# Pipelining the per-head normalisation, handing the mixer output to the output projection in parts, and reordering that projection's contraction

A Trainium2 kernel in raw Bass, reviewed for correctness before it was run.

## The reference

~~~python
import jax, jax.numpy as jnp
from jax import lax
import numpy as np
D_MODEL = 1024
BATCH = 1
SEQ = 512
DEPTH = 2
DEC_BATCH = 8
DEC_SEQ = 1
PAST_LEN = 4096
PAGE_SIZE = 128
D_MIX = D_MODEL
POOL_WIDTH = D_MIX // 4
POOL_WINDOWS = (2, 4, 8, 16)
POOL_GROUPS = len(POOL_WINDOWS)
POOL_GROUP_DIM = POOL_WIDTH // POOL_GROUPS
POOL_STATE = max(POOL_WINDOWS) - 1
MLSTM_WIDTH = D_MIX // 2
MLSTM_HEADS = 4
MLSTM_HEAD_DIM = MLSTM_WIDTH // MLSTM_HEADS
MLSTM_CHUNK = 128
GMLP_WIDTH = D_MIX // 4
GMLP_GROUPS = 4
GMLP_GROUP_DIM = GMLP_WIDTH // GMLP_GROUPS
GMLP_CHUNK = 128
D_IN = POOL_WIDTH + 4 * MLSTM_WIDTH + 2 * MLSTM_HEADS + 2 * GMLP_WIDTH
D_FF = 2816
N_EXPERTS = 8
TOP_K = 2
D_FF_EXPERT = 1408
PLE_DIM = 256
N_DENSE = (DEPTH + 1) // 2
N_MOE = DEPTH // 2
RMS_EPS = 1e-6
kernel_name = "hybrid_pool_mlstm_gmlp_decoder_step"
def _rms_norm(x, w):
    xf = x.astype(jnp.float32)
    y = xf * lax.rsqrt(jnp.mean(xf * xf, axis=-1, keepdims=True) + RMS_EPS)
    return (y * w.astype(jnp.float32)).astype(x.dtype)
def _pool_mixer(u_prev, u, start_pos, pool_w, pool_scale):
    B, L, _ = u.shape
    n_prev = u_prev.shape[1]
    ext = jnp.concatenate([u_prev.astype(u.dtype), u], axis=1)
    L_ext = ext.shape[1]
    pos = start_pos - n_prev + jnp.arange(L_ext)
    ext_f = ext.astype(jnp.float32)
    cs = jnp.cumsum(ext_f, axis=1)
    outs = []
    for g, w in enumerate(POOL_WINDOWS):
        sl = slice(g * POOL_GROUP_DIM, (g + 1) * POOL_GROUP_DIM)
        csg = cs[..., sl]
        shifted = jnp.pad(csg, ((0, 0), (w, 0), (0, 0)))[:, :L_ext]
        cnt = jnp.minimum(w, pos + 1).astype(jnp.float32)
        outs.append((csg - shifted) / cnt[None, :, None] - ext_f[..., sl])
    pooled = jnp.stack(outs, axis=2)[:, n_prev:]
    y = jnp.einsum('blgc,gcd->blgd', pooled, pool_w.astype(jnp.float32)).reshape(B, L, POOL_WIDTH)
    y = y * pool_scale.astype(jnp.float32)
    return y.astype(u.dtype), ext[:, -POOL_STATE:]
def _mlstm_chunk(carry, xs):
    C, n, m = carry
    q, k, v, ig, lf = xs
    c = q.shape[1]
    b = jnp.cumsum(lf, axis=1)
    causal = jnp.tril(jnp.ones((c, c), dtype=bool))
    dmat = b[:, :, None, :] - b[:, None, :, :] + ig[:, None, :, :]
    dmat = jnp.where(causal[None, :, :, None], dmat, -jnp.inf)
    g = b + m[:, None, :]
    m_t = jnp.maximum(g, jnp.max(dmat, axis=2))
    wts = jnp.exp(dmat - m_t[:, :, None, :]) * jnp.einsum('bthd,bshd->btsh', q, k)
    inter = jnp.exp(g - m_t)
    num = inter[..., None] * jnp.einsum('bthk,bhkv->bthv', q, C) + jnp.einsum('btsh,bshv->bthv', wts, v)
    den = inter * jnp.einsum('bthk,bhk->bth', q, n) + jnp.sum(wts, axis=2)
    h = num / jnp.maximum(jnp.abs(den), jnp.exp(-m_t))[..., None]
    m_new = m_t[:, -1]
    decay = jnp.exp(b[:, -1] + m - m_new)
    w_s = jnp.exp(b[:, -1:] - b + ig - m_new[:, None])
    C_new = decay[..., None, None] * C + jnp.einsum('bsh,bshk,bshv->bhkv', w_s, k, v)
    n_new = decay[..., None] * n + jnp.einsum('bsh,bshk->bhk', w_s, k)
    return (C_new, n_new, m_new), h
def _mlstm(q, k, v, ig, lf, C, n, m):
    B, L, H, Dh = q.shape
    c = MLSTM_CHUNK if L % MLSTM_CHUNK == 0 else L
    nc = L // c
    def to_chunks(a):
        return jnp.moveaxis(a.reshape((B, nc, c) + a.shape[2:]), 1, 0)
    (C, n, m), h = lax.scan(_mlstm_chunk, (C, n, m), tuple(to_chunks(a) for a in (q, k, v, ig, lf)))
    h = jnp.moveaxis(h, 0, 1).reshape(B, L, H, Dh)
    return h, C, n, m
def _gmlp(u, v, norm_w, ws, bs):
    B, L, _ = u.shape
    vn = _rms_norm(v.reshape(B, L, GMLP_GROUPS, GMLP_GROUP_DIM), norm_w.reshape(GMLP_GROUPS, GMLP_GROUP_DIM))
    c = min(GMLP_CHUNK, L)
    vc = vn.reshape(B, L // c, c, GMLP_GROUPS, GMLP_GROUP_DIM)
    wm = jnp.tril(ws[:, :c, :c])
    mixed = jnp.einsum('gts,bnsgd->bntgd', wm, vc) + bs[:, :c].T[None, None, :, :, None]
    y = u.reshape(B, L // c, c, GMLP_GROUPS, GMLP_GROUP_DIM) * mixed
    return y.reshape(B, L, GMLP_WIDTH).astype(u.dtype), vn.reshape(B, L, GMLP_WIDTH)
def _swiglu(h, wg, wu, wd):
    return (jax.nn.silu(h @ wg) * (h @ wu)) @ wd
def _moe(h, router_w, router_b, wg, wu, wd):
    logits = (h @ router_w).astype(jnp.float32) + router_b.astype(jnp.float32)
    probs = jax.nn.softmax(logits, axis=-1)
    top_p, top_i = lax.top_k(probs, TOP_K)
    top_p = top_p / jnp.sum(top_p, axis=-1, keepdims=True)
    gates = jnp.sum(jax.nn.one_hot(top_i, N_EXPERTS, dtype=jnp.float32) * top_p[..., None], axis=-2)
    y = jnp.zeros(h.shape, jnp.float32)
    for e in range(N_EXPERTS):
        y = y + gates[..., e:e + 1] * _swiglu(h, wg[e], wu[e], wd[e]).astype(jnp.float32)
    return y.astype(h.dtype)
def _mixer(h, i, W, pool_prev, C, n, m, start_pos):
    B, L, _ = h.shape
    z = h @ W['w_in'][i]
    sizes = [POOL_WIDTH, MLSTM_WIDTH, MLSTM_WIDTH, MLSTM_WIDTH, MLSTM_WIDTH,
             MLSTM_HEADS, MLSTM_HEADS, GMLP_WIDTH, GMLP_WIDTH]
    cuts = [int(s) for s in np.cumsum(sizes)[:-1]]
    u_pool, q, k, v, o, ig, fg, gu, gv = jnp.split(z, cuts, axis=-1)
    y_pool, pool_new = _pool_mixer(pool_prev, u_pool, start_pos, W['pool_w'][i], W['pool_scale'][i])
    f32 = jnp.float32
    shp = (B, L, MLSTM_HEADS, MLSTM_HEAD_DIM)
    qh = q.astype(f32).reshape(shp)
    kh = k.astype(f32).reshape(shp) * (MLSTM_HEAD_DIM ** -0.5)
    vh = v.astype(f32).reshape(shp)
    ig_t = ig.astype(f32) + W['mlstm_b_i'][i].astype(f32)
    lf_t = jax.nn.log_sigmoid(fg.astype(f32) + W['mlstm_b_f'][i].astype(f32))
    hm, C_new, n_new, m_new = _mlstm(qh, kh, vh, ig_t, lf_t, C.astype(f32), n.astype(f32), m.astype(f32))
    hm = _rms_norm(hm, W['mlstm_norm_w'][i].reshape(MLSTM_HEADS, MLSTM_HEAD_DIM)).reshape(B, L, MLSTM_WIDTH)
    y_m = (jax.nn.sigmoid(o.astype(f32)) * hm).astype(h.dtype)
    y_g, gv_rows = _gmlp(gu, gv, W['gmlp_norm_w'][i], W['gmlp_ws'][i], W['gmlp_bs'][i])
    out = jnp.concatenate([y_pool, y_m, y_g], axis=-1) @ W['w_out'][i]
    return out, pool_new, C_new, n_new, m_new, gv_rows
def _trunk(x, p, pool_prev, C0, n0, m0, start_pos, W):
    pools, Cs, ns, ms, gvs = [], [], [], [], []
    for i in range(DEPTH):
        h = _rms_norm(x, W['norm_mix_pre'][i])
        mix, pool_new, C_new, n_new, m_new, gv_rows = _mixer(h, i, W, pool_prev[i], C0[i], n0[i], m0[i], start_pos)
        x = x + _rms_norm(mix, W['norm_mix_post'][i])
        h = _rms_norm(x, W['norm_ffn_pre'][i])
        if i % 2 == 0:
            j = i // 2
            f = _swiglu(h, W['ffn_w_gate'][j], W['ffn_w_up'][j], W['ffn_w_down'][j])
        else:
            j = i // 2
            f = _moe(h, W['moe_router_w'][j], W['moe_router_b'][j], W['moe_w_gate'][j], W['moe_w_up'][j], W['moe_w_down'][j])
        x = x + _rms_norm(f, W['norm_ffn_post'][i])
        gate = jax.nn.sigmoid(_rms_norm(x, W['norm_ple'][i]) @ W['ple_w_gate'][i])
        x = x + gate * (p[i].astype(x.dtype) @ W['ple_w_proj'][i])
        pools.append(pool_new); Cs.append(C_new); ns.append(n_new); ms.append(m_new); gvs.append(gv_rows)
    return x, jnp.stack(pools), jnp.stack(Cs), jnp.stack(ns), jnp.stack(ms), jnp.stack(gvs)
def setup_inputs(seed: int = 0) -> dict:
    key = jax.random.key(seed)
    ks = iter(jax.random.split(key, 64))
    nrm = lambda shape, s=1.0: jax.random.normal(next(ks), shape, jnp.float32) * s
    gain = lambda shape: 1.0 + nrm(shape, 0.1)
    H, Dh = MLSTM_HEADS, MLSTM_HEAD_DIM
    return {
        'x_prompt': nrm((BATCH, SEQ, D_MODEL)),
        'x_sample': nrm((DEC_BATCH, DEC_SEQ, D_MODEL)),
        'state_pool': nrm((DEPTH, DEC_BATCH, POOL_STATE, POOL_WIDTH)),
        'state_mlstm_C': nrm((DEPTH, DEC_BATCH, H, Dh, Dh), 0.1),
        'state_mlstm_n': nrm((DEPTH, DEC_BATCH, H, Dh), 0.3),
        'state_mlstm_m': nrm((DEPTH, DEC_BATCH, H), 0.5),
        'p_prompt': nrm((DEPTH, BATCH, SEQ, PLE_DIM)),
        'p_sample': nrm((DEPTH, DEC_BATCH, DEC_SEQ, PLE_DIM)),
        'norm_mix_pre': gain((DEPTH, D_MODEL)),
        'norm_mix_post': gain((DEPTH, D_MODEL)),
        'norm_ffn_pre': gain((DEPTH, D_MODEL)),
        'norm_ffn_post': gain((DEPTH, D_MODEL)),
        'norm_ple': gain((DEPTH, D_MODEL)),
        'w_in': nrm((DEPTH, D_MODEL, D_IN), D_MODEL ** -0.5),
        'pool_w': nrm((DEPTH, POOL_GROUPS, POOL_GROUP_DIM, POOL_GROUP_DIM), POOL_GROUP_DIM ** -0.5),
        'pool_scale': gain((DEPTH, POOL_WIDTH)),
        'mlstm_b_i': nrm((DEPTH, H), 0.1),
        'mlstm_b_f': jnp.linspace(3.0, 6.0, H, dtype=jnp.float32)[None, :] + nrm((DEPTH, H), 0.1),
        'mlstm_norm_w': gain((DEPTH, MLSTM_WIDTH)),
        'gmlp_norm_w': gain((DEPTH, GMLP_WIDTH)),
        'gmlp_ws': nrm((DEPTH, GMLP_GROUPS, GMLP_CHUNK, GMLP_CHUNK), 0.5 * GMLP_CHUNK ** -0.5),
        'gmlp_bs': 1.0 + nrm((DEPTH, GMLP_GROUPS, GMLP_CHUNK), 0.1),
        'w_out': nrm((DEPTH, D_MIX, D_MODEL), D_MIX ** -0.5),
        'ffn_w_gate': nrm((N_DENSE, D_MODEL, D_FF), D_MODEL ** -0.5),
        'ffn_w_up': nrm((N_DENSE, D_MODEL, D_FF), D_MODEL ** -0.5),
        'ffn_w_down': nrm((N_DENSE, D_FF, D_MODEL), D_FF ** -0.5),
        'moe_router_w': nrm((N_MOE, D_MODEL, N_EXPERTS), D_MODEL ** -0.5),
        'moe_router_b': nrm((N_MOE, N_EXPERTS), 0.01),
        'moe_w_gate': nrm((N_MOE, N_EXPERTS, D_MODEL, D_FF_EXPERT), D_MODEL ** -0.5),
        'moe_w_up': nrm((N_MOE, N_EXPERTS, D_MODEL, D_FF_EXPERT), D_MODEL ** -0.5),
        'moe_w_down': nrm((N_MOE, N_EXPERTS, D_FF_EXPERT, D_MODEL), D_FF_EXPERT ** -0.5),
        'ple_w_gate': nrm((DEPTH, D_MODEL, D_MODEL), D_MODEL ** -0.5),
        'ple_w_proj': nrm((DEPTH, PLE_DIM, D_MODEL), PLE_DIM ** -0.5),
    }
def reference(x_prompt, x_sample, state_pool, state_mlstm_C, state_mlstm_n, state_mlstm_m, p_prompt, p_sample,
              norm_mix_pre, norm_mix_post, norm_ffn_pre, norm_ffn_post, norm_ple, w_in, pool_w, pool_scale,
              mlstm_b_i, mlstm_b_f, mlstm_norm_w, gmlp_norm_w, gmlp_ws, gmlp_bs, w_out,
              ffn_w_gate, ffn_w_up, ffn_w_down, moe_router_w, moe_router_b, moe_w_gate, moe_w_up, moe_w_down,
              ple_w_gate, ple_w_proj):
    W = dict(norm_mix_pre=norm_mix_pre, norm_mix_post=norm_mix_post, norm_ffn_pre=norm_ffn_pre,
             norm_ffn_post=norm_ffn_post, norm_ple=norm_ple, w_in=w_in, pool_w=pool_w, pool_scale=pool_scale,
             mlstm_b_i=mlstm_b_i, mlstm_b_f=mlstm_b_f, mlstm_norm_w=mlstm_norm_w, gmlp_norm_w=gmlp_norm_w,
             gmlp_ws=gmlp_ws, gmlp_bs=gmlp_bs, w_out=w_out, ffn_w_gate=ffn_w_gate, ffn_w_up=ffn_w_up,
             ffn_w_down=ffn_w_down, moe_router_w=moe_router_w, moe_router_b=moe_router_b,
             moe_w_gate=moe_w_gate, moe_w_up=moe_w_up, moe_w_down=moe_w_down,
             ple_w_gate=ple_w_gate, ple_w_proj=ple_w_proj)
    H, Dh = MLSTM_HEADS, MLSTM_HEAD_DIM
    B = x_prompt.shape[0]
    pool0 = jnp.zeros((DEPTH, B, 0, POOL_WIDTH), x_prompt.dtype)
    C0 = jnp.zeros((DEPTH, B, H, Dh, Dh), jnp.float32)
    n0 = jnp.zeros((DEPTH, B, H, Dh), jnp.float32)
    m0 = jnp.zeros((DEPTH, B, H), jnp.float32)
    y_prompt, pool_p, C_p, n_p, m_p, _gv_p = _trunk(x_prompt, p_prompt, pool0, C0, n0, m0, 0, W)
    y_sample, pool_s, C_s, n_s, m_s, gv_s = _trunk(x_sample, p_sample, state_pool, state_mlstm_C,
                                                  state_mlstm_n, state_mlstm_m, PAST_LEN, W)
    return (y_prompt, y_sample, pool_p, C_p, n_p, m_p, pool_s, C_s, n_s, m_s, gv_s)
_drawn_inputs = setup_inputs
def setup_inputs(seed=0):
    import zlib
    import numpy as np
    out = dict(_drawn_inputs(seed))
    spreads = {}
    factors = {}
    for name, (base, spread) in spreads.items():
        noise = np.random.default_rng([zlib.crc32(name.encode()), seed]).standard_normal(out[name].shape)
        drawn = base * np.exp(spread * noise) if base else spread * noise
        out[name] = __import__('jax').numpy.asarray(drawn.astype(out[name].dtype))
    for name, factor in factors.items():
        out[name] = (out[name] * factor).astype(out[name].dtype)
    return out
~~~

## The kernel before

This version passed the check below.

Parts that the change does not touch are left out, as marked.

~~~python
import concourse.bass as bass
from concourse import mybir
from contextlib import ExitStack
f32 = mybir.dt.float32
f32r = mybir.dt.float32r
u32 = mybir.dt.uint32
ACT = mybir.ActivationFunctionType
ALU = mybir.AluOpType
AXX = mybir.AxisListType.X
P = 128
DEPTH, DM, SEQ, NB = 2, 1024, 512, 8
TOK = SEQ + NB
HALF = TOK // 2
DC = DM // P
TT = SEQ // P
H, DH = 4, 128
NE, FS = 8, 1408
FCH = FS // P
KMAX = FCH
EPS = 1e-6
QS = float(DH) ** -0.5
PLE = 256
WINDOWS = (2, 4, 8, 16)
PST = 15
D_IN = 2824
GATE_COL = 2304
GW = 36
Z_POOL, Z_Q, Z_K, Z_V, Z_O, Z_GU, Z_GV = 0, 2, 6, 10, 14, 18, 20
WIN_P, WOUT_P, GU_P, DOWN_P, PLE_P = 11, 4, 11, 4, 8
LN_EXP_SET = 6
P_AFTER = (4, 6)
CAP = 160
CAP2 = CAP - P
NMIN = 192
NSLOT = NE * CAP
SLICES = (2, NE)
def win_base(L):
    return 0 if L == 0 else ple_base(0) + PLE_P
def wout_base(L):
    return win_base(L) + WIN_P
def ffn_base(L):
    return wout_base(L) + WOUT_P
def ple_base(L):
    return ffn_base(L) + SLICES[L] * (GU_P + DOWN_P)
LAST_PAIR = ple_base(DEPTH - 1) + PLE_P - 1
MIX_PRE, MIX_POST, FFN_PRE, FFN_POST, PLE_PRE = range(5)
R_F, R_IG, R_EM, R_G, R_M, R_A = range(6)
C_ID, C_BLK, C_TRI, C_ONE, C_MEAN, C_MEANH, C_INVW, C_RC, C_VAL = 0, 128, 256, 384, 385, 386, 387, 389, 421
NCONST = C_VAL + 5
def build(nc, A, O):
    ctx = ExitStack()
    with ctx:
        def sb(name, shape, dt=f32):
            return ctx.enter_context(nc.sbuf_tensor(name, shape, dt))
        def sem(name):
            return ctx.enter_context(nc.semaphore(name))
        x = sb("x", [P, DC, TOK])
        with nc.sbuf_tensor("z_before_xg", [P, 8 * TOK], f32), \
                nc.sbuf_tensor("xg", [P, DC, 2, CAP], f32r) as xg:
# ... lines 60 to 75 left out
        with nc.sbuf_tensor("h_hi", [P, DC, TOK], f32r) as h_hi, \
                nc.sbuf_tensor("h_lo", [P, DC, TOK], f32r) as h_lo:
            pass
        ra = sb("region_a", [P, 2 * DC * TOK])
        with nc.sbuf_tensor("gs", [P, FCH, 2, CAP], f32r) as gs:
            pass
        with nc.sbuf_tensor("htok", [P, 5, DM], f32) as htok:
            pass
        with nc.sbuf_tensor("rows", [H, 6, TOK], f32) as rows:
            pass
        with nc.sbuf_tensor("yrow", [P, 2, 2, DM], f32) as yrow, nc.sbuf_tensor("ctok", [P, 2, DM], f32) as ctok:
            pass
        with nc.sbuf_tensor("gu_hi", [P, FCH, TOK], f32r) as gu_hi, \
                nc.sbuf_tensor("gu_lo", [P, FCH, TOK], f32r) as gu_lo:
            pass
        y_hi = sb("y_hi", [P, DC, TOK], f32r)
        with nc.sbuf_tensor("gsq", [P, 2, TOK], f32) as gsq:
# ... lines 93 to 95 left out
        EXT = PST + SEQ
        with nc.sbuf_tensor("p_hi", [P, 2, TOK], f32r) as p_hi, \
                nc.sbuf_tensor("p_lo", [P, 2, TOK], f32r) as p_lo:
            pass
        rc = sb("region_c", [P, 2, 2, EXT])
        with nc.sbuf_tensor("wlo", [P, 4, KMAX * P], f32r) as wlo:
# ... lines 102 to 108 left out
        with nc.sbuf_tensor("ys1", [P, DM], f32) as ys1:
# ... lines 110 to 141 left out
        grow = sb("grow", [NE, TOK])
        def view(region, at, *shape):
            n = 1
            for s in shape:
# ... lines 146 to 170 left out
        vnt, a = view(ra, a, 2, TT, P)
        assert a <= a_nd + H * TOK
        gr, a = view(ra, a_nd + H * TOK, 2, TOK)
        Cb, a = view(rb, 0, 3, H, P)
        Ct, a = view(rb, a, H, P)
        vs, a = view(rb, a, H, P)
        us, a = view(rb, a, 2, P)
        nst, a = view(rb, a, P)
        nout, a = view(rb, a, P)
        assert a <= 2 * (FCH - DC) * TOK
        pst = Ct[:, :, :].rearrange("p a b -> p (a b)")[:, 0:256]
        gvo = Ct[:, :, :].rearrange("p a b -> p (a b)")[:, 256:512]
        hs1, hs2 = E[:, :, :].rearrange("p a b -> p (a b)"), W[:, :, :].rearrange("p a b -> p (a b)")
        ident = const[:, C_ID:C_ID + P]
        blk = const[:, C_BLK:C_BLK + P]
        tri = const[:, C_TRI:C_TRI + P]
        one = const[:, C_ONE:C_ONE + 1]
        def bcol(c):
            return const[:, c:c + 1].to_broadcast([P, P])
        def pick(k, n, m=P):
            return const[0:k, n:n + 1].to_broadcast([k, m])
        def two(ap):
            return ap.rearrange("p (a b) -> p a b", b=HALF)
        xslot = nc.dram_tensor("xslot", ((NE + 1) * CAP, DM), f32).ap()
        yslot = nc.dram_tensor("yslot", (NSLOT + 1, DM), f32).ap()
        lin = ctx.enter_context(nc.psum_tensor("lin", [P, 4, 512], f32))
        aux = ctx.enter_context(nc.psum_tensor("aux", [P, 4, 512], f32))
# ... lines 198 to 248 left out
        block = ctx.enter_context(nc.Block())
        def pair_loop(eng, base, pairs, par, body, peel=False):
            turns = (pairs - 1) // 2
            if peel or isinstance(base, int) and base == 0:
# ... lines 253 to 266 left out
        def expert_par(a):
            return (ffn_base(1) + a * (GU_P + DOWN_P)) % 2
        def kcs(phase):
            return {"win": (8, 8), "wout": (8, 8), "gu": (8, 8), "down": (11, 11), "ple": (8, 2)}[phase]
        @block.sync
# ... lines 272 to 332 left out
        def _(pool):
# ... lines 334 to 363 left out
            for L in range(DEPTH):
# ... lines 365 to 420 left out
                pool.tensor_tensor(rows[:, R_G, SEQ:TOK], tsm[:, :], rows[:, R_M, SEQ:TOK],
                                   ALU.subtract).then_inc(gate_g, 1)
                if L == 0:
                    xflat = xslot.rearrange("(p r) c -> p r c", r=12)
# ... lines 425 to 435 left out
                pool.wait_ge(gate_g, L + 1)
                pool.dma_start(O["new_m_prompt"][L].rearrange("a h -> h a"), rows[:, R_M, SEQ - 1:SEQ]).then_inc(m_out, 16)
                pool.dma_start(O["new_m_sample"][L].rearrange("b h -> h b"), rows[:, R_M, SEQ:TOK]).then_inc(m_out, 16)
                pool.wait_ge(pool_e, 2 * L + 2)
                pool.dma_start(O["new_pool_sample"][L, :, PST - 1, :], us[0:NB, :, :].rearrange("p a b -> p (a b)")).then_inc(out_st, 16)
# ... lines 441 to 452 left out
                for h in range(H):
                    hn = H * L + h
                    for i in range(TT):
# ... lines 456 to 458 left out
                        pool.affine_select(out=E[:, i % 2, 0:P], in_=E[:, i % 2, 0:P], compare_op=ALU.is_ge, fill=0.0,
                                           base=0, pattern=[[1, P]], channel_multiplier=-1).then_inc(e_mask, 1)
                        pool.wait_ge(kv_ev, hn + 1)
                        if i == 3:
                            pool.wait_ge(e_mask, n + 1)
                        if i == 0 and h:
                            pool.wait_ge(c_ready, hn)
                        pool.tensor_scalar(kw[:, i], ktok[:, i], E[:, i % 2, w - 1:w], None, ALU.mult).then_inc(kw_ready, 1)
                    pool.wait_ge(c_ev, hn + 1)
                    pool.dma_start(O["new_C_prompt"][L, 0, h], Cout[:, 0:P]).then_inc(c_out, 16)
                    pool.dma_start(O["new_n_prompt"][L, 0, h].rearrange("(k a) -> k a", a=1), Cout[:, P:P + 1]).then_inc(c_out, 16)
                for h in range(H):
                    hn = H * L + h
                    if h == 0:
                        pool.wait_ge(st_dd, L + 1)
                        pool.wait_ge(nd_max, H * (L + 1))
                    pool.tensor_tensor(D[:, h], D[:, h], D[:, h], ALU.mult).then_inc(hd2, 1)
                pool.wait_ge(sig_o, L + 1)
                for h in range(H):
                    hn = H * L + h
                    pool.wait_ge(hy, hn + 1)
                    pool.tensor_tensor(z[:, Z_O + h], num[:, h], z[:, Z_O + h], ALU.mult).then_inc(hy2, 1)
                pool.wait_ge(y_ok, L + 1)
                pool.dma_start(p_tok[:, 0:TT, :], A["p_prompt"][L, 0].rearrange("(t p) c -> p t c", p=P)).then_inc(p_in, 16)
                pool.dma_start(p_tok[0:NB, TT, :], A["p_sample"][L, :, 0, :]).then_inc(p_in, 16)
                add_x(2 * L)
                pool.wait_ge(r_ready, 5 * L + 3)
                if L:
                    pool.memset(ytb[:, :, :], 0.0)
                pool.memset(acc[:, :, :], 0.0).then_inc(acc0, 1)
                if L:
                    pool.wait_ge(hx_ok, DC)
                    pool.wait_ge(rt_idx, 1)
                    pool.wait_ge(x_zero, 16 * 12)
                    for t in range(5):
                        n = P if t < TT else NB
                        for k in range(2):
                            pool.indirect_dma_start(out=xslot[:, :], out_offset=bass.IndirectOffsetOnAxis(ap=idxu[0:n, t, k:k + 1], axis=0),
                                                    in_=htok[0:n, t, :], in_offset=None, bounds_check=NSLOT - 1,
                                                    oob_is_err=False).then_inc(xs_scat, 16)
                    pool.wait_ge(xs_scat, 16 * 10)
                    def load_slots(at):
                        pool.dma_start(xs[:, 0, :], xslot[bass.ds(at, P), :]).then_inc(xs_in, 16)
                        pool.dma_start(xs[0:CAP2, 1, :], xslot[bass.ds(at + P, CAP2), :]).then_inc(xs_in, 16)
                    load_slots(0)
                    with pool.Fori(0, NE) as e:
# ... lines 505 to 510 left out
                    for t in range(5):
# ... lines 512 to 514 left out
                        for k in range(2):
                            pool.indirect_dma_start(out=yrow[0:n, t % 2, k, :], out_offset=None, in_=yslot[:, :],
                                                    in_offset=bass.IndirectOffsetOnAxis(ap=idxu[0:n, t, k:k + 1], axis=0),
                                                    bounds_check=NSLOT, oob_is_err=False).then_inc(y_back[t % 2], 16)
                add_x(2 * L + 1)
            pool.wait_ge(out_st, 16 * 5 * DEPTH)
            pool.wait_ge(m_out, 16 * 2 * DEPTH)
            pool.wait_ge(c_out, 16 * 2 * H * DEPTH)
            pool.wait_ge(C_st, 16 * NB * DEPTH)
        @block.tensor
        def _(pe):
# ... lines 526 to 535 left out
                last.then_inc(x_t, 1)
            for c in range(DC):
                last = nc.tensor.transpose(lin[:, 0, c * NB:(c + 1) * NB], x_tok[0:NB, TT, c * P:(c + 1) * P], ident[0:NB, 0:NB])
            last.then_inc(xs_t, 1)
            def mean(N, c):
                pe.wait_ge(sq_ready, N * DC + c + 1)
                for a in range(2):
                    last = mm(aux[:, a, 0:HALF], bcol(C_MEAN), two(sq[:, c % 4])[:, a], c == 0, c == DC - 1)
                last.then_inc(sq_used, 1)
            def norm(N):
                for c in range(DC):
                    mean(N, c)
            def slab(q, par, s, kc, rhs_hi, rhs_lo, h_count=None):
                w = 2 * par + s
                pe.wait_ge(lo_done, q * 2 + (s + 1))
                if not (isinstance(q, int) and q == 0):
                    pe.wait_ge(pair_free[s], q)
                for k in range(kc):
                    whk, wlk = whi[:, w, k * P:(k + 1) * P], wlo[:, w, k * P:(k + 1) * P]
                    st, en = k == 0, k == kc - 1
                    if h_count is not None:
                        pe.wait_ge(h_ready, h_count + k + 1)
                    for a in range(2):
                        o = lin[:, 2 * s + a, 0:HALF]
                        mm(o, whk, two(rhs_hi[:, k])[:, a], st, False)
                        mm(o, whk, two(rhs_lo[:, k])[:, a], False, False)
                    for a in range(2):
                        last = mm(lin[:, 2 * s + a, 0:HALF], wlk, two(rhs_hi[:, k])[:, a], False, en)
                last.then_inc(pe_slab, 1)
            def stream(base, pairs, kc, rhs, h_count=None, after_slab=None):
                def body(q, i, par):
                    for s in range(2):
                        slab(q, par, s, kc[s], *rhs[s], h_count if isinstance(i, int) and i == 0 and s == 0 else None)
                        if after_slab is not None:
                            after_slab(2 * i + s)
                pair_loop(pe, base, pairs, base % 2, body, peel=h_count is not None)
            hh, yy, gg, pp = (h_hi, h_lo), (y_hi, y_lo), (gu_hi, gu_lo), (p_hi, p_lo)
            for L in range(DEPTH):
                norm(5 * L)
                pe.wait_ge(gw_lo, L + 1)
                for k in range(DC):
                    pe.wait_ge(h_ready, DC * 3 * L + k + 1)
                    gk = slice(k * GW, k * GW + P)
                    for a in range(2):
                        o = aux[:, 2 + a, 0:HALF]
                        mm(o, gwh[:, gk], two(h_hi[:, k])[:, a], k == 0, False)
                        mm(o, gwh[:, gk], two(h_lo[:, k])[:, a], False, False)
                        last = mm(o, gwl[:, gk], two(h_hi[:, k])[:, a], False, k == DC - 1)
# ... lines 584 to 628 left out
                pe.wait_ge(gate_em, L + 1)
                pe.wait_ge(g_y, L + 1)
                for i in range(TT):
                    last = nc.tensor.transpose(aux[:, 0, i * H:(i + 1) * H], rows[:, R_A, i * P:(i + 1) * P], ident[0:H, 0:H])
# ... lines 633 to 658 left out
                for h in range(H):
                    hn = H * L + h
                    if h:
                        pe.wait_ge(nd_max, hn)
                        pe.wait_ge(nd_ev, hn)
                        pe.wait_ge(c_ev, hn)
                    else:
                        pe.wait_ge(st_dd, L + 1)
# ... lines 667 to 676 left out
                    for i in range(TT):
# ... lines 678 to 680 left out
                        mm(aux[:, 0, i * P:SEQ], vtok[:, i, 0:P], W[:, i % 2, 0:w], i == 0, i == TT - 1)
                        mm(aux[:, 1, i * P:SEQ], bcol(C_ONE), W[:, i % 2, 0:w], i == 0, i == TT - 1).then_inc(w_used, 1)
                    pe.wait_ge(e_ready, TT * (hn + 1))
                    pe.wait_ge(kw_ready, TT * (hn + 1))
                    for i in range(TT):
                        last = mm(aux[:, 2, 0:P + 1], kw[:, i], vtok[:, i, :], i == 0, i == TT - 1)
                    last.then_inc(c_ready, 1)
                for h in range(H):
                    hn = H * L + h
                    pe.wait_ge(hq, hn + 1)
                    if h == 0:
                        pe.wait_ge(nd_max, H * (L + 1))
                    for a in range(2):
                        last = mm(aux[:, a, 0:HALF], bcol(C_MEANH), two(hs1[:, 0:TOK])[:, a])
                    last.then_inc(hm, 1)
                pe.wait_ge(y_ok, L + 1)
                def with_wout(n):
                    if n:
                        mean(5 * L + 1, n - 1)
                    if n + 1 in P_AFTER:
                        j = P_AFTER.index(n + 1)
                        if j == 0:
                            pe.wait_ge(p_in, 32 * (L + 1))
                        else:
                            pe.wait_ge(p_ok, 2 * L + 1)
                        for t in range(TT):
                            nc.tensor.transpose(aux[:, 2, t * P:(t + 1) * P], p_tok[:, t, j * P:(j + 1) * P], ident)
                        nc.tensor.transpose(aux[:, 3, 0:NB], p_tok[0:NB, TT, j * P:(j + 1) * P], ident[0:NB, 0:NB]).then_inc(p_t, 1)
                stream(wout_base(L), WOUT_P, kcs("wout"), (yy, yy), after_slab=with_wout)
                mean(5 * L + 1, DC - 1)
                norm(5 * L + 2)
                if L:
                    for c in range(DC):
                        pe.wait_ge(ht_ready, DC * (3 * L + 1) + c + 1)
                        if c >= 2:
                            pe.wait_ge(hx_ok, c - 1)
                        else:
                            pe.wait_ge(r_ready, 5 * L + 3)
                        for t in range(TT):
                            nc.tensor.transpose(aux[:, 2 + c % 2, t * P:(t + 1) * P], ht[:, c % 2, t * P:(t + 1) * P], ident)
                        nc.tensor.transpose(aux[0:NB, c % 2, 0:P], ht[:, c % 2, SEQ:TOK], ident).then_inc(hx_t, 1)
                if L:
                    pe.wait_ge(h_ready, DC * (3 * L + 2))
                    pe.wait_ge(rw_lo, 1)
                    pe.wait_ge(hx_ok, DC)
# ... lines 726 to 749 left out
                    pe.wait_ge(rt_row, 1)
                    def slots_in(e, k, first=False):
                        if k == 0:
                            pe.wait_ge(xs_in, e * 32 + 32)
# ... lines 754 to 758 left out
                    def rows_out(e, d):
# ... lines 760 to 763 left out
                        nc.tensor.transpose(aux[0:CAP2, 2 + d % 2, P:2 * P], ytb[:, d % 2, P:CAP], ident).then_inc(yx_t, 1)
                    def slab_slots(q, par, s, kc, rhs):
                        w = 2 * par + s
                        pe.wait_ge(lo_done, q * 2 + (s + 1))
# ... lines 768 to 774 left out
                    def expert(e, par, slots):
                        b = e * (GU_P + DOWN_P) + ffn_base(1)
                        def gu(q, i, par):
                            for s in range(2):
                                if slots:
# ... lines 780 to 813 left out
                    with pe.Fori(0, NE // 2) as j:
                        for a in range(2):
                            run(j * 2 + a, expert_par(a))
                    pe.wait_ge(pair_free[0], ple_base(1))
                    pe.wait_ge(pair_free[1], ple_base(1))
                    for t in range(5):
                        n = P if t < TT else NB
                        pe.wait_ge(cb_b, t + 1)
                        if t >= 2:
                            pe.wait_ge(cb_acc, t - 1)
                        for c in range(DC):
                            last = nc.tensor.transpose(lin[:, 2 * (t % 2) + c // 4, (c % 4) * P:(c % 4) * P + n],
                                                       ctok[0:n, t % 2, c * P:(c + 1) * P], ident[0:n, 0:n])
                        last.then_inc(cb_t, 1)
                    pe.wait_ge(cb_acc, 5)
                else:
                    for e in range(SLICES[0]):
                        b = ffn_base(0) + e * (GU_P + DOWN_P)
                        stream(b, GU_P, kcs("gu"), (hh, hh), h_count=DC if e == 0 else None)
                        pe.wait_ge(gu_ok, GU_P * (e + 1))
                        if e == 0:
                            stream(b + GU_P, DOWN_P, kcs("down"), (gg, gg))
                        else:
                            stream(b + GU_P, DOWN_P, kcs("down"), (gg, gg),
                                   after_slab=lambda n: mean(5 * L + 3, n - 1) if n else None)
                            mean(5 * L + 3, DC - 1)
                if L:
                    norm(5 * L + 3)
                norm(5 * L + 4)
                stream(ple_base(L), PLE_P, kcs("ple"), (hh, pp), h_count=DC * (3 * L + 2))
            pe.wait_ge(pair_free[1], LAST_PAIR + 1)
            pe.wait_ge(ple_x, DC * DEPTH)
            for t in range(TT + 1):
                n = P if t < TT else NB
                if t:
                    pe.wait_ge(yt_ev, t)
                for c in range(DC):
                    last = nc.tensor.transpose(lin[0:n, c // 4, (c % 4) * P:(c % 4 + 1) * P], x[:, c, t * P:t * P + n], ident)
                last.then_inc(yt_t, 1)
        @block.scalar
        def _(act):
            def cp(out, in_, **k):
                return nc.scalar.activation(out, in_, ACT.Copy, **k)
            def split(q, par, s, kc):
                slot = 2 * par + s
                act.wait_ge(staged[slot], (q + (2 - par)) * 8)
                cp(whi[:, slot, 0:kc * P], wst[:, slot, 0:kc * P]).then_inc(hi_done, 1)
            def stream(base, pairs, kc, after, take, table=None, par=None):
                if table == ACT.Ln:
                    log_exp_table()
# ... lines 864 to 874 left out
            act.wait_ge(cols_t, 1)
            cp(cols[:, :], aux[:, 3, 0:96]).then_inc(cols_ok, 1)
            for s in range(2):
                split(0, 0, s, DC)
# ... lines 879 to 883 left out
            act.wait_ge(x_ok, DC + 1)
            def square(N, c, src):
                if N or c >= 4:
                    act.wait_ge(sq_used, N * DC + max(c - 3, 0))
                nc.scalar.activation(two(sq[:, c % 4]), src, ACT.Square).then_inc(sq_ready, 1)
            def root(N):
                act.wait_ge(sq_used, (N + 1) * DC)
# ... lines 891 to 893 left out
            def log_exp_table():
                act.add_instruction(mybir.InstLoadActFuncSet(name=nc.get_next_instruction_name(), act_func_set_id=LN_EXP_SET,
                                                             engine=mybir.EngineType.Activation, ins=[], outs=[]))
            def norm_x(N, ready=None):
                for c in range(DC):
                    if ready is not None:
# ... lines 900 to 902 left out
            def added(N):
                def wait(c):
                    act.wait_ge((x_dve, x_pool)[c % 2], N * DC // 2 + c // 2 + 1)
                return wait
            def round_h(N, rows_too=False):
                for c in range(DC):
                    act.wait_ge(ht_ready, N * DC + c + 1)
                    cp(h_hi[:, c], ht[:, c % 2]).then_inc(h_hi_ok, 1)
                    if rows_too:
                        act.wait_ge(hx_t, c + 1)
                        cp(htok[:, 0:TT, c * P:(c + 1) * P], aux[:, 2 + c % 2, :].rearrange("p (t d) -> p t d", d=P))
                        cp(htok[0:NB, TT, c * P:(c + 1) * P], aux[0:NB, c % 2, 0:P]).then_inc(hx_ok, 1)
            def rsqrt(out, in_, eps=True):
                if eps:
                    nc.scalar.activation(out, in_, ACT.Ln, bias=epsc[:, :])
# ... lines 918 to 921 left out
            for L in range(DEPTH):
                act.wait_ge(gw_in, 32 * (L + 1))
                cp(gwh[:, :], gwf[:, :]).then_inc(gw_ok, 1)
                log_exp_table()
                norm_x(5 * L, (lambda c: act.wait_ge(ple_x, DC * (L - 1) + c + 1)) if L else None)
                round_h(3 * L)
                act.wait_ge(gates, L + 1)
# ... lines 929 to 940 left out
                def take_z(s, q, i):
                    act.wait_ge(pe_slab, q * 2 + (s + 1))
                    cp(z[:, bass.ds(i * 2 + s, 1)].rearrange("p a (b c) -> p (a b) c", c=HALF),
                       lin[:, 2 * s:2 * s + 2, 0:HALF]).then_inc(pair_free[s], 1)
                stream(win_base(L), WIN_P, kcs("win"), kcs("wout"), take_z)
                act.wait_ge(pair_free[0], wout_base(L))
                act.wait_ge(pair_free[1], wout_base(L))
                nc.scalar.activation(z[:, Z_O:Z_O + H], z[:, Z_O:Z_O + H], ACT.Sigmoid).then_inc(sig_o, 1)
                log_exp_table()
                act.wait_ge(pool_t, L + 1)
# ... lines 951 to 954 left out
                for j in range(2):
                    nc.scalar.activation(gr[:, j], z[:, Z_GV + j], ACT.Square).then_inc(g_sq, 1)
                for j in range(2):
                    act.wait_ge(g_mean, 2 * L + j + 1)
                    rsqrt(two(gr[:, j]), lin[:, 2:4, 0:HALF]).then_inc(g_r, 1)
                act.wait_ge(pool_mm, L + 1)
                for j in range(2):
# ... lines 962 to 990 left out
                act.wait_ge(cq_done, NB * (L + 1))
                cp(num[:, :, SEQ:TOK], lin[:, 2, 0:H * NB].rearrange("p (h b) -> p h b", b=NB)).then_inc(st_num, 1)
                for h in range(H):
                    hn = H * L + h
# ... lines 995 to 1009 left out
                                             bias=acol[:, i, h:h + 1]).then_inc(e_ready, 1)
                    act.wait_ge(w_used, TT * (hn + 1))
                    cp(num[:, h, 0:SEQ], aux[:, 0, :])
                    nc.scalar.activation(D[:, h, 0:SEQ], aux[:, 1, :], ACT.Abs).then_inc(nd_ev, 1)
                    act.wait_ge(c_ready, hn + 1)
                    if h:
                        act.wait_ge(c_out, 32 * hn)
                    elif L:
                        act.wait_ge(c_out, 32 * H * L)
                    cp(Cout[:, :], aux[:, 2, 0:P + 1]).then_inc(c_ev, 1)
                act.wait_ge(st_num, L + 1)
                act.wait_ge(nd_ev, H * (L + 1))
                for h in range(H):
                    hn = H * L + h
                    nc.scalar.activation(hs1[:, 0:TOK], num[:, h], ACT.Square).then_inc(hq, 1)
                    act.wait_ge(ha, hn + 1)
                    if h:
                        act.wait_ge(hy, hn)
                    rsqrt(hs2[:, 0:TOK], hs1[:, 0:TOK], False).then_inc(hr, 1)
                act.wait_ge(hy2, H * (L + 1))
                act.wait_ge(g_y, L + 1)
                act.wait_ge(m_out, 32 * (L + 1))
                cp(y_hi[:, 0:2], z[:, Z_POOL:Z_POOL + 2])
                cp(y_hi[:, 2:6], z[:, Z_O:Z_O + H])
                cp(y_hi[:, 6:8], z[:, Z_GU:Z_GU + 2]).then_inc(y_hi_ok, 1)
                act.wait_ge(y_ok, L + 1)
                def take_wout(s, q, i):
                    n = 2 * i + s
                    act.wait_ge(pe_slab, q * 2 + (s + 1))
                    square(5 * L + 1, n, lin[:, 2 * s:2 * s + 2, 0:HALF])
                    cp(two(acc[:, n]), lin[:, 2 * s:2 * s + 2, 0:HALF]).then_inc(pair_free[s], 1)
                    if n in P_AFTER:
                        j = P_AFTER.index(n)
                        act.wait_ge(p_t, 2 * L + j + 1)
                        cp(p_hi[:, j, 0:SEQ], aux[:, 2, :])
                        cp(p_hi[:, j, SEQ:TOK], aux[:, 3, 0:NB]).then_inc(p_hi_ok, 1)
                stream(wout_base(L), WOUT_P, kcs("wout"), kcs("gu"), take_wout)
                root(5 * L + 1)
                norm_x(5 * L + 2, added(2 * L))
                round_h(3 * L + 1, L == 1)
                if L:
# ... lines 1051 to 1093 left out
                    def gate_row(e):
                        act.wait_ge(gb_mm, e + 1)
                        cp(two(gb), aux[:, 2:4, 0:HALF]).then_inc(gb_ok, 1)
                    gate_row(0)
                    for k in range(DC):
# ... lines 1099 to 1115 left out
                else:
                    for e in range(SLICES[0]):
                        b = ffn_base(0) + e * (GU_P + DOWN_P)
                        def take_gu0(s, q, i):
                            if s == 0:
                                act.wait_ge(pe_slab, q * 2 + 1)
                                nc.scalar.activation(two(sg), lin[:, 0:2, 0:HALF], ACT.Silu).then_inc(pair_free[0], 1)
                            else:
                                act.wait_ge(pair_free[1], q + 1)
# ... lines 1125 to 1154 left out
        def _(dve):
# ... lines 1156 to 1193 left out
            def normed(N, w):
                for c in range(DC + 1):
                    if c < DC:
                        if N or c >= 2:
                            dve.wait_ge((x_dve, x_pool)[c % 2], N * DC // 2 + c // 2)
                        stt(ut[:, c % 2], acc[:, c], cols[:, w + c:w + c + 1], rn, ALU.mult, ALU.mult).then_inc(ut_ready, 1)
                    if c % 2:
                        dve.wait_ge(ut_ready, N * DC + c)
                        tt(x[:, c - 1], x[:, c - 1], ut[:, 0], ALU.add).then_inc(x_dve, 1)
            def add_rows(t):
                n = P if t < TT else NB
                dve.wait_ge(cb_t, t + 1)
                o = acc[:, :, t * P:t * P + n].rearrange("p (a c) t -> p a c t", a=2)
                i = lin[:, 2 * (t % 2):2 * (t % 2) + 2, :].rearrange("p a (c t) -> p a c t", t=P)[:, :, :, 0:n]
                tt(o, o, i, ALU.add).then_inc(cb_acc, 1)
            for s in range(2):
                split(0, 0, s, DC)
            dve.wait_ge(cols_ok, 1)
            dve.wait_ge(x_ok, DC + 1)
            for L in range(DEPTH):
                dve.wait_ge(gw_ok, L + 1)
                tt(gwl[:, :], gwf[:, :], gwh[:, :].bitcast(f32), ALU.subtract).then_inc(gw_lo, 1)
                dve.wait_ge(r_ready, 1 + 5 * L)
                make_h(3 * L, 8 * L)
# ... lines 1218 to 1241 left out
                for j in range(2):
                    dve.wait_ge(g_r, 2 * L + j + 1)
                    stt(z[:, Z_GV + j], z[:, Z_GV + j], cols[:, 92 + 2 * L + j:93 + 2 * L + j], gr[:, j], ALU.mult, ALU.mult).then_inc(g_vn, 1)
                dve.wait_ge(g_vn, 2 * L + 2)
                dve.wait_ge(pool_mm, L + 1)
# ... lines 1247 to 1250 left out
                for j in range(2):
                    dve.wait_ge(g_mix, 2 * L + j + 1)
                    tt(z[:, Z_GU + j, 0:SEQ], z[:, Z_GU + j, 0:SEQ], aux[:, j, :], ALU.mult)
                    last = tt(z[:, Z_GU + j, SEQ:TOK], z[:, Z_GU + j, SEQ:TOK], gsq[:, j, SEQ:TOK], ALU.mult)
                last.then_inc(g_y, 1)
                dve.wait_ge(st_ev, L + 1)
                nv = nn.rearrange("p b h -> p h b")
# ... lines 1258 to 1271 left out
                for h in range(H):
                    hn = H * L + h
                    for i in range(TT):
                        n = TT * hn + i
                        dve.wait_ge(e_mask, n + 1)
                        dve.wait_ge(s_ready, n + 1)
                        if n >= 2:
                            dve.wait_ge(w_used, n - 1)
                        w = SEQ - i * P
                        stt(W[:, i % 2, 0:w], lin[:, i, 0:w], QS, E[:, i % 2, 0:w], ALU.mult, ALU.mult).then_inc(w_ready, 1)
                    dve.wait_ge(nd_ev, hn + 1)
                    tt(D[:, h, 0:SEQ], D[:, h, 0:SEQ], aux[:, 3, :], ALU.max).then_inc(nd_max, 1)
                for h in range(H):
                    hn = H * L + h
                    dve.wait_ge(hm, hn + 1)
                    dve.wait_ge(hd2, hn + 1)
                    stt(two(hs1[:, 0:TOK]), two(D[:, h]), EPS, aux[:, 0:2, 0:HALF], ALU.mult, ALU.add).then_inc(ha, 1)
                    dve.wait_ge(hr, hn + 1)
                    stt(num[:, h], num[:, h], cols[:, 84 + 4 * L + h:85 + 4 * L + h], hs2[:, 0:TOK], ALU.mult, ALU.mult).then_inc(hy, 1)
                dve.wait_ge(y_hi_ok, L + 1)
                tt(y_lo[:, 0:2], z[:, Z_POOL:Z_POOL + 2], y_hi[:, 0:2].bitcast(f32), ALU.subtract)
                tt(y_lo[:, 2:6], z[:, Z_O:Z_O + H], y_hi[:, 2:6].bitcast(f32), ALU.subtract)
                tt(y_lo[:, 6:8], z[:, Z_GU:Z_GU + 2], y_hi[:, 6:8].bitcast(f32), ALU.subtract).then_inc(y_ok, 1)
                def lo_of_p(s, q, i):
                    n = 2 * i + s
                    if n in P_AFTER:
                        j = P_AFTER.index(n)
                        dve.wait_ge(p_hi_ok, 2 * L + j + 1)
                        tt(p_lo[:, j, 0:SEQ], aux[:, 2, :], p_hi[:, j, 0:SEQ].bitcast(f32), ALU.subtract)
                        tt(p_lo[:, j, SEQ:TOK], aux[:, 3, 0:NB], p_hi[:, j, SEQ:TOK].bitcast(f32), ALU.subtract).then_inc(p_ok, 1)
                stream(wout_base(L), WOUT_P, kcs("wout"), kcs("gu"), lo_of_p)
                dve.wait_ge(r_ready, 1 + 5 * L + 1)
                normed(2 * L, 16 + 8 * L)
                dve.wait_ge(r_ready, 1 + 5 * L + 2)
                make_h(3 * L + 1, 32 + 8 * L, L == 1)
                if L == 0:
                    nc.vector.tensor_copy(rwh[:, :, :], rwf[:, :, :])
                    dve.drain()
                    tt(rwl[:, :, :], rwf[:, :, :], rwh[:, :, :].bitcast(f32), ALU.subtract).then_inc(rw_lo, 1)
                else:
                    dve.wait_ge(rt_lg, 1)
# ... lines 1313 to 1320 left out
                    for t in range(5):
                        nc.vector.max_index(topi[:, t], top[:, t], lg[:, t])
                    tt(gwt[:, :, 1], top[:, :, 1], top[:, :, 0], ALU.subtract).then_inc(rt_max, 1)
                    dve.drain()
                    nc.vector.tensor_copy(topf[:, :, :], topi[:, :, :])
# ... lines 1326 to 1330 left out
                    dve.drain()
                    tt(msk[:, :, :], oh[:, 0], oh[:, 1], ALU.add).then_inc(rt_oh, 1)
                    dve.wait_ge(rt_e, 1)
                    nc.vector.tensor_scalar(gwt[:, :, 0], gwt[:, :, 1], -1.0, 1.0, ALU.mult, ALU.add)
# ... lines 1335 to 1362 left out
                if L:
# ... lines 1364 to 1366 left out
                    def slots_lo(e, k):
                        dve.wait_ge(xg_hi, e * DC + (k + 1))
                        tt(xg[:, k, 1], aux[:, k % 2, 0:CAP], xg[:, k, 0].bitcast(f32), ALU.subtract).then_inc(xg_ok, 1)
                    def expert(e, par, slots):
                        b = e * (GU_P + DOWN_P) + ffn_base(1)
# ... lines 1372 to 1469 left out
_INS = ["x_prompt", "x_sample", "state_pool", "state_mlstm_C", "state_mlstm_n", "state_mlstm_m", "p_prompt", "p_sample",
# ... lines 1471 to 1474 left out
_OUTS = [("y_prompt", (1, SEQ, DM)), ("y_sample", (NB, 1, DM)),
# ... lines 1476 to 1480 left out
def kernel(**inputs):
# ... lines 1482 to 1498 left out
    for name in _INS + ["shape_constants"]:
        a = np.ascontiguousarray(const if name == "shape_constants" else inputs[name])
        arrays[f"in_{name}"] = a
        A[name] = nc.dram_tensor(f"in_{name}", a.shape, mb.dt.from_np(a.dtype), kind="ExternalInput").ap()
    for name, shape in _OUTS:
        O[name] = nc.dram_tensor(f"out_{name}", shape, mb.dt.float32, kind="ExternalOutput").ap()
# ... lines 1505 to 1508 left out
~~~

## The change

The normalisation of the four mLSTM heads ran strictly one head after another, and the output projection waited for the whole hi/lo split of the mixer output. The new version overlaps the heads with two sets of work buffers and two pairs of PSUM banks. It splits the mixer output in six parts as they become ready. The first output-projection slab consumes the parts in that order (pool, gMLP, then the heads), waiting per contraction chunk through a general `ready` callback.

~~~diff
--- before.py
+++ after.py
@@ -27,8 +27,9 @@
 GW = 36
 Z_POOL, Z_Q, Z_K, Z_V, Z_O, Z_GU, Z_GV = 0, 2, 6, 10, 14, 18, 20
 WIN_P, WOUT_P, GU_P, DOWN_P, PLE_P = 11, 4, 11, 4, 8
 LN_EXP_SET = 6
+Y_ORDER, Y_PARTS = (0, 1, 6, 7, 2, 3, 4, 5), 6
 P_AFTER = (4, 6)
 CAP = 160
 CAP2 = CAP - P
 NMIN = 192
@@ -179,9 +180,10 @@
         nout, a = view(rb, a, P)
         assert a <= 2 * (FCH - DC) * TOK
         pst = Ct[:, :, :].rearrange("p a b -> p (a b)")[:, 0:256]
         gvo = Ct[:, :, :].rearrange("p a b -> p (a b)")[:, 256:512]
-        hs1, hs2 = E[:, :, :].rearrange("p a b -> p (a b)"), W[:, :, :].rearrange("p a b -> p (a b)")
+        hs1 = [E[:, :, :].rearrange("p a b -> p (a b)")[:, 0:TOK], W[:, :, :].rearrange("p a b -> p (a b)")[:, 0:TOK]]
+        hs2 = [ra[:, 0:TOK], ra[:, TOK:2 * TOK]]
         ident = const[:, C_ID:C_ID + P]
         blk = const[:, C_BLK:C_BLK + P]
         tri = const[:, C_TRI:C_TRI + P]
         one = const[:, C_ONE:C_ONE + 1]
@@ -477,9 +479,9 @@
                 for h in range(H):
                     hn = H * L + h
                     pool.wait_ge(hy, hn + 1)
                     pool.tensor_tensor(z[:, Z_O + h], num[:, h], z[:, Z_O + h], ALU.mult).then_inc(hy2, 1)
-                pool.wait_ge(y_ok, L + 1)
+                pool.wait_ge(y_ok, Y_PARTS * (L + 1))
                 pool.dma_start(p_tok[:, 0:TT, :], A["p_prompt"][L, 0].rearrange("(t p) c -> p t c", p=P)).then_inc(p_in, 16)
                 pool.dma_start(p_tok[0:NB, TT, :], A["p_sample"][L, :, 0, :]).then_inc(p_in, 16)
                 add_x(2 * L)
                 pool.wait_ge(r_ready, 5 * L + 3)
@@ -544,32 +546,33 @@
                 last.then_inc(sq_used, 1)
             def norm(N):
                 for c in range(DC):
                     mean(N, c)
-            def slab(q, par, s, kc, rhs_hi, rhs_lo, h_count=None):
+            def slab(q, par, s, kc, rhs_hi, rhs_lo, order=None, ready=None):
+                ks = range(kc) if order is None else order
                 w = 2 * par + s
                 pe.wait_ge(lo_done, q * 2 + (s + 1))
                 if not (isinstance(q, int) and q == 0):
                     pe.wait_ge(pair_free[s], q)
-                for k in range(kc):
+                for k in ks:
                     whk, wlk = whi[:, w, k * P:(k + 1) * P], wlo[:, w, k * P:(k + 1) * P]
-                    st, en = k == 0, k == kc - 1
-                    if h_count is not None:
-                        pe.wait_ge(h_ready, h_count + k + 1)
+                    st, en = k == ks[0], k == ks[-1]
+                    if ready is not None:
+                        ready(k)
                     for a in range(2):
                         o = lin[:, 2 * s + a, 0:HALF]
                         mm(o, whk, two(rhs_hi[:, k])[:, a], st, False)
                         mm(o, whk, two(rhs_lo[:, k])[:, a], False, False)
                     for a in range(2):
                         last = mm(lin[:, 2 * s + a, 0:HALF], wlk, two(rhs_hi[:, k])[:, a], False, en)
                 last.then_inc(pe_slab, 1)
-            def stream(base, pairs, kc, rhs, h_count=None, after_slab=None):
+            def stream(base, pairs, kc, rhs, ready=None, after_slab=None, order=None):
                 def body(q, i, par):
                     for s in range(2):
-                        slab(q, par, s, kc[s], *rhs[s], h_count if isinstance(i, int) and i == 0 and s == 0 else None)
+                        slab(q, par, s, kc[s], *rhs[s], order, ready if isinstance(i, int) and i == 0 and s == 0 else None)
                         if after_slab is not None:
                             after_slab(2 * i + s)
-                pair_loop(pe, base, pairs, base % 2, body, peel=h_count is not None)
+                pair_loop(pe, base, pairs, base % 2, body, peel=ready is not None)
             hh, yy, gg, pp = (h_hi, h_lo), (y_hi, y_lo), (gu_hi, gu_lo), (p_hi, p_lo)
             for L in range(DEPTH):
                 norm(5 * L)
                 pe.wait_ge(gw_lo, L + 1)
@@ -689,12 +692,15 @@
                     hn = H * L + h
                     pe.wait_ge(hq, hn + 1)
                     if h == 0:
                         pe.wait_ge(nd_max, H * (L + 1))
+                    if h == 1:
+                        pe.wait_ge(c_ev, H * (L + 1))
+                    if h >= 2:
+                        pe.wait_ge(ha, hn - 1)
                     for a in range(2):
-                        last = mm(aux[:, a, 0:HALF], bcol(C_MEANH), two(hs1[:, 0:TOK])[:, a])
+                        last = mm(aux[:, 2 * (h % 2) + a, 0:HALF], bcol(C_MEANH), two(hs1[h % 2])[:, a])
                     last.then_inc(hm, 1)
-                pe.wait_ge(y_ok, L + 1)
                 def with_wout(n):
                     if n:
                         mean(5 * L + 1, n - 1)
                     if n + 1 in P_AFTER:
@@ -705,9 +711,11 @@
                             pe.wait_ge(p_ok, 2 * L + 1)
                         for t in range(TT):
                             nc.tensor.transpose(aux[:, 2, t * P:(t + 1) * P], p_tok[:, t, j * P:(j + 1) * P], ident)
                         nc.tensor.transpose(aux[:, 3, 0:NB], p_tok[0:NB, TT, j * P:(j + 1) * P], ident[0:NB, 0:NB]).then_inc(p_t, 1)
-                stream(wout_base(L), WOUT_P, kcs("wout"), (yy, yy), after_slab=with_wout)
+                pe.wait_ge(ha, H * (L + 1))
+                stream(wout_base(L), WOUT_P, kcs("wout"), (yy, yy), after_slab=with_wout, order=Y_ORDER,
+                       ready=lambda k: pe.wait_ge(y_ok, Y_PARTS * L + (1, 1, 3, 4, 5, 6, 2, 2)[k]))
                 mean(5 * L + 1, DC - 1)
                 norm(5 * L + 2)
                 if L:
                     for c in range(DC):
@@ -828,9 +836,9 @@
                     pe.wait_ge(cb_acc, 5)
                 else:
                     for e in range(SLICES[0]):
                         b = ffn_base(0) + e * (GU_P + DOWN_P)
-                        stream(b, GU_P, kcs("gu"), (hh, hh), h_count=DC if e == 0 else None)
+                        stream(b, GU_P, kcs("gu"), (hh, hh), ready=(lambda k: pe.wait_ge(h_ready, DC + k + 1)) if e == 0 else None)
                         pe.wait_ge(gu_ok, GU_P * (e + 1))
                         if e == 0:
                             stream(b + GU_P, DOWN_P, kcs("down"), (gg, gg))
                         else:
@@ -839,9 +847,9 @@
                             mean(5 * L + 3, DC - 1)
                 if L:
                     norm(5 * L + 3)
                 norm(5 * L + 4)
-                stream(ple_base(L), PLE_P, kcs("ple"), (hh, pp), h_count=DC * (3 * L + 2))
+                stream(ple_base(L), PLE_P, kcs("ple"), (hh, pp), ready=lambda k: pe.wait_ge(h_ready, DC * (3 * L + 2) + k + 1))
             pe.wait_ge(pair_free[1], LAST_PAIR + 1)
             pe.wait_ge(ple_x, DC * DEPTH)
             for t in range(TT + 1):
                 n = P if t < TT else NB
@@ -1018,22 +1026,28 @@
                         act.wait_ge(c_out, 32 * H * L)
                     cp(Cout[:, :], aux[:, 2, 0:P + 1]).then_inc(c_ev, 1)
                 act.wait_ge(st_num, L + 1)
                 act.wait_ge(nd_ev, H * (L + 1))
-                for h in range(H):
-                    hn = H * L + h
-                    nc.scalar.activation(hs1[:, 0:TOK], num[:, h], ACT.Square).then_inc(hq, 1)
-                    act.wait_ge(ha, hn + 1)
-                    if h:
-                        act.wait_ge(hy, hn)
-                    rsqrt(hs2[:, 0:TOK], hs1[:, 0:TOK], False).then_inc(hr, 1)
-                act.wait_ge(hy2, H * (L + 1))
-                act.wait_ge(g_y, L + 1)
-                act.wait_ge(m_out, 32 * (L + 1))
-                cp(y_hi[:, 0:2], z[:, Z_POOL:Z_POOL + 2])
-                cp(y_hi[:, 2:6], z[:, Z_O:Z_O + H])
-                cp(y_hi[:, 6:8], z[:, Z_GU:Z_GU + 2]).then_inc(y_hi_ok, 1)
-                act.wait_ge(y_ok, L + 1)
+                for t in range(H + 2):
+                    if t < H:
+                        if t >= 2:
+                            act.wait_ge(hr, H * L + t - 1)
+                        nc.scalar.activation(hs1[t % 2], num[:, t], ACT.Square).then_inc(hq, 1)
+                    if 1 <= t <= H:
+                        h = t - 1
+                        act.wait_ge(ha, H * L + h + 1)
+                        if h >= 2:
+                            act.wait_ge(hy, H * L + h - 1)
+                        rsqrt(hs2[h % 2], hs1[h % 2], False).then_inc(hr, 1)
+                    if t == 1:
+                        act.wait_ge(g_y, L + 1)
+                        act.wait_ge(m_out, 32 * (L + 1))
+                        cp(y_hi[:, 0:2], z[:, Z_POOL:Z_POOL + 2]).then_inc(y_hi_ok, 1)
+                        cp(y_hi[:, 6:8], z[:, Z_GU:Z_GU + 2]).then_inc(y_hi_ok, 1)
+                    if t >= 2:
+                        h = t - 2
+                        act.wait_ge(hy2, H * L + h + 1)
+                        cp(y_hi[:, 2 + h], z[:, Z_O + h]).then_inc(y_hi_ok, 1)
                 def take_wout(s, q, i):
                     n = 2 * i + s
                     act.wait_ge(pe_slab, q * 2 + (s + 1))
                     square(5 * L + 1, n, lin[:, 2 * s:2 * s + 2, 0:HALF])
@@ -1280,19 +1294,25 @@
                         w = SEQ - i * P
                         stt(W[:, i % 2, 0:w], lin[:, i, 0:w], QS, E[:, i % 2, 0:w], ALU.mult, ALU.mult).then_inc(w_ready, 1)
                     dve.wait_ge(nd_ev, hn + 1)
                     tt(D[:, h, 0:SEQ], D[:, h, 0:SEQ], aux[:, 3, :], ALU.max).then_inc(nd_max, 1)
-                for h in range(H):
-                    hn = H * L + h
-                    dve.wait_ge(hm, hn + 1)
-                    dve.wait_ge(hd2, hn + 1)
-                    stt(two(hs1[:, 0:TOK]), two(D[:, h]), EPS, aux[:, 0:2, 0:HALF], ALU.mult, ALU.add).then_inc(ha, 1)
-                    dve.wait_ge(hr, hn + 1)
-                    stt(num[:, h], num[:, h], cols[:, 84 + 4 * L + h:85 + 4 * L + h], hs2[:, 0:TOK], ALU.mult, ALU.mult).then_inc(hy, 1)
-                dve.wait_ge(y_hi_ok, L + 1)
-                tt(y_lo[:, 0:2], z[:, Z_POOL:Z_POOL + 2], y_hi[:, 0:2].bitcast(f32), ALU.subtract)
-                tt(y_lo[:, 2:6], z[:, Z_O:Z_O + H], y_hi[:, 2:6].bitcast(f32), ALU.subtract)
-                tt(y_lo[:, 6:8], z[:, Z_GU:Z_GU + 2], y_hi[:, 6:8].bitcast(f32), ALU.subtract).then_inc(y_ok, 1)
+                for t in range(H + 2):
+                    if t < H:
+                        dve.wait_ge(hm, H * L + t + 1)
+                        dve.wait_ge(hd2, H * L + t + 1)
+                        stt(two(hs1[t % 2]), two(D[:, t]), EPS, aux[:, 2 * (t % 2):2 * (t % 2) + 2, 0:HALF], ALU.mult, ALU.add).then_inc(ha, 1)
+                    if 1 <= t <= H:
+                        h = t - 1
+                        dve.wait_ge(hr, H * L + h + 1)
+                        stt(num[:, h], num[:, h], cols[:, 84 + 4 * L + h:85 + 4 * L + h], hs2[h % 2], ALU.mult, ALU.mult).then_inc(hy, 1)
+                    if t == 1:
+                        for n, (at, src) in enumerate(((0, Z_POOL), (6, Z_GU))):
+                            dve.wait_ge(y_hi_ok, Y_PARTS * L + n + 1)
+                            tt(y_lo[:, at:at + 2], z[:, src:src + 2], y_hi[:, at:at + 2].bitcast(f32), ALU.subtract).then_inc(y_ok, 1)
+                    if t >= 2:
+                        h = t - 2
+                        dve.wait_ge(y_hi_ok, Y_PARTS * L + h + 3)
+                        tt(y_lo[:, 2 + h], z[:, Z_O + h], y_hi[:, 2 + h].bitcast(f32), ALU.subtract).then_inc(y_ok, 1)
                 def lo_of_p(s, q, i):
                     n = 2 * i + s
                     if n in P_AFTER:
                         j = P_AFTER.index(n)
~~~

## The check

The check is the build for the chip, then a run in the instruction-level simulator with its race detector on. The run must end, and the outputs must be finite and agree with the reference within bounds. The ways it can end:

A. it passes
B. a data race: two accesses to the same memory (SBUF, PSUM or DRAM) that nothing orders, a PSUM bank conflict among them
C. a semaphore race: a wait that different increments can meet, or an increment or clear that is not ordered with a wait and can change what the wait sees
D. deadlock or hang: instructions wait on each other for ever, whether the build finds the cycle, the simulator stops, or the run times out
E. NaN or inf turns up in an output or on the way
F. wrong values: finite, but they differ from the reference by more than the check allows
G. a read of memory that was never written or still holds another tile's data, or an access out of bounds
H. the build refuses the kernel: no space, an operand or instruction that the hardware rules do not allow, or a check of the builder such as low-precision accumulation
I. the chip stops the program with an error

## The review, before the run

**New `hs2` storage.** This place deserves the least trust. `hs2 = [ra[:, 0:TOK], ra[:, TOK:2 * TOK]]` claims columns 0..1039 of region_a, whose leading views are in omitted lines.
- It would break if `E`, `W`, `num` or `D` lay there. The name `a_nd`, and the placing of `gr` at `a_nd + H * TOK`, suggest that num and D start after other views. `ktok`, `vtok` and `kw` would fit in front.
- Those three are dead by then. ACT has waited `c_ready` for the last head, which follows `kw_ready` and PE's last read of `vtok`.
- `Cout` still has DMAs in flight. The claim would break too if it lay in columns 0..1039.

**`hs1` (E and W).**
- Before ACT's first Square, E and W are released by `w_used` and `c_ready`.
- `hs1[0]` is rewritten at t=2. By then `ha` for head 0 covers PE's read and DVE's write, and `hr` ≥ H·L+1 covers ACT's own read.
- `hs1[1]` at t=3 follows the same pattern.

**`hs2` reuse.** Head 2 waits `hy` ≥ H·L+1 and head 3 waits H·L+2, so DVE has read the earlier value.

**PSUM.**
- Heads alternate `aux[0:2]` and `aux[2:4]`.
- Head 0 waits `nd_max`, and ACT's reads of `aux[:, 0:2]` precede `hq`.
- Head 1 needs banks 2 and 3: `c_ev` H·(L+1) frees bank 2 and the `nd_max` wait frees bank 3.
- Heads 2 and 3 wait `ha` H·L+1 and H·L+2.
- `pe.wait_ge(ha, H * (L + 1))` precedes the means and transposes of `with_wout`.
- `lin` was last read before `hq` (`st_num`) or before `w_ready`.

**Deadlock trace, counts relative to H·L.**
- ACT posts hq1 and hq2, then waits ha1.
- DVE posts ha1 and ha2, then waits hr1. ACT posts hr1 and the two early copies, then hq3, before it waits hy2 = 1.
- hy1 comes from DVE at t=1, before DVE waits for `y_hi_ok`.
- ha3 needs hm3, which needs hq3 and ha1; both are already posted. Head 3 repeats this with hq4 and ha2. No cycle appears.

**Counts.**
- `y_hi_ok` gets 2+4 = 6 per layer from ACT, and `y_ok` gets 2+4 = 6 from DVE, matching `Y_PARTS`.
- In the order 0,1,6,7,2,3,4,5 the table gives y_ok waits of 1,1,2,2,3,4,5,6.
- Slab s=1 has no `ready`, but PE runs in order and has already seen 6.
- Pool waits the full 6·(L+1).

**Early writes to `y_hi`.** `rows` appears to share its start, six TOK-wide columns on partitions 0–3. At t=1 ACT writes columns 0:2 (the R_F and R_IG rows) and 6:8, after `ha`, `g_y` and `m_out`. Columns 2:6 are written only after `hy2`. PE's uses of `rows` come before its first `hm`, so they are ordered. `gsq` probably shares `y_lo[0:2]`, and it was last used before `g_y`.

**Removed `act.wait_ge(y_ok, ...)`.** `acc` may reuse early columns of `z`. ACT writes `acc` only after `pe_slab` for the first slab, and that slab waited `y_ok` 6, so DVE's reads of `z` are done.

**Slab.** `st` and `en` follow `ks[0]` and `ks[-1]`, so chunk 0 opens the group and chunk 5 closes it. The PSUM page's rule that the first matmul of a group resets the written bits still holds. Weight indices still use k. Only the summation order changes.

**Peeling.** `peel` is now true for wout, with 4 pairs. `with_wout` needs Python integers, so those pairs must remain unrolled. The body of `pair_loop` is omitted. Peeling already works at both parities for 11 pairs and at 8 pairs; combining it with 4 pairs is new. This is the second doubt.

**Shapes and numerics.** `hs1` and `hs2` entries are [P, TOK] f32, and `two` splits them into 2×260. Each DVE operation has at most one PSUM input. The formulas are unchanged.

A 82%, B 6%, C 1%, D 2%, E 1%, F 3%, G 1%, H 4%, I 0%.

Forecast: A.

## The result

The version passed the check.

## Why

The check passed in one run; the arguments below come from the printed lines.

**Two heads in flight.**
- The heads alternate between `hs1[h % 2]` and `aux[:, 2 * (h % 2) + a, 0:HALF]`.
- ACT posts `hq` for head 1 before it waits `ha` for head 0, so PE may write head 1's mean while DVE still reads head 0's. The second pair of banks makes that safe. With the old `aux[:, a, 0:HALF]`, PE could have overwritten head 0's mean before DVE read it (not run).
- Head 2 returns to banks 0 and 1 after `pe.wait_ge(ha, hn - 1)`, which is H·L+1. Its `hq` implies the same, since ACT waits that `ha` at t=1, before the Square at t=2.
- Head 1 enters banks 2 and 3 after `pe.wait_ge(c_ev, H * (L + 1))` and the `nd_max` wait of head 0.

**Scratch reuse.**
- `hs1[0]` is rewritten at t=2. `ha` for head 0 covers PE's read and DVE's write, and `act.wait_ge(hr, H * L + t - 1)` covers ACT's own read.
- `hs2[0]` is rewritten for head 2 after `hy` reaches H·L+1, when DVE has finished with it.

**No cycle.**
- In step t DVE posts `ha` for head t before it waits `hr` for head t−1, and before that step's waits for `y_hi_ok`.
- In step t ACT posts `hq` for head t before it waits `ha` for head t−1, and before that step's wait for `hy2`.
- `hy2` comes from Pool, whose `sig_o` wait ACT satisfied before this loop, and needs an `hy` that DVE posts one step earlier than ACT's wait.

**Six parts.**
- Per layer ACT adds 2 + 4 to `y_hi_ok`, and DVE adds 2 + 4 to `y_ok`. One engine does all the increments of each, in program order.
- The table `(1, 1, 3, 4, 5, 6, 2, 2)[k]` is indexed by chunk, not by position. Read in `Y_ORDER` it gives 1, 1, 2, 2, 3, 4, 5, 6.
- Listed by position but still indexed by k, it would give chunk 2 a wait of 2, when head 0's part arrives only at 3. PE would still read finished data, because chunks 6 and 7 come earlier in `Y_ORDER` and would wait for 5 and 6; the cost would be the lost overlap with the heads (not run).

**Contraction order.** `st, en = k == ks[0], k == ks[-1]` follows the actual order. `Y_ORDER` starts at 0, so the old `k == 0` would still have picked the right first chunk. An order starting with a head would not have been so lucky: the clearing matmul would come mid-group and lose the earlier products (not run).

**The dropped ACT wait.** ACT no longer waits `y_ok` before `take_wout`. Its first Square and its first copy into `acc` come after `pe_slab` of the first slab. That slab waited for all six parts, so DVE's reads of `z` are finished by then.

**What the evidence does not settle.**
- The views at the front of `ra`, which `hs2` now covers, are in left-out lines. The pass shows no conflict in this run but does not name what lies there.
- The body of `pair_loop` is partly left out. That peeling works with four pairs rests on the pass.
- No run has any of the new waits removed, so the run does not show which of them are redundant.

## On a chip

The PSUM page says that two engines on the same bank and quadrant at once raise an error on a chip, so correctness there rests on the printed bank alternation and the `hm`, `ha`, `c_ev` and `nd_max` waits, which no chip run shown has exercised. Nothing shown says how much time the overlap saves on a chip.

## The review in hindsight

The forecast was right. The deciding step was the trace with actual counts: it followed `hq`, `ha`, `hr`, `hy` and `hy2` across ACT, DVE, PE and Pool, then read the `y_ok` table in `Y_ORDER` to get 1, 1, 2, 2, 3, 4, 5, 6. It also tied the dropped ACT wait to `pe_slab` instead of assuming it was spare.

Its two remaining doubts, the new home of `hs2` and the peeled loop with four pairs, both rested on left-out lines and were named as doubts; the pass shows no fault in either.

One small gap: for the dropped wait it discussed only `acc`. The Square into `sq` in `take_wout` comes first, and the same `pe_slab` wait orders it.

## What to carry to other kernels

When a serial loop becomes a pipeline, check that every buffer used by two trips at once has its own copy, PSUM banks included, and find the wait that frees each copy for the trip after next. When one "all ready" count is split into parts, write out the consumer's waits in its real order and compare each with the producer's increment that covers that chunk. When the contraction is reordered, tie the first-matmul flag to the first chunk issued, because by the PSUM page that matmul clears the written bits. When a wait is removed, look for another wait that still implies it.
